# A change to a kernel

A Trainium2 kernel in raw Bass. Each change is traced through the code before it is run; then its result is given, and at the end why.

## The inputs

From the reference program:

~~~python
D_MODEL = 1024
BATCH = 1
SEQ = 256
DEPTH = 2
GRID_W = 64
CTX_LEN = 256
N_EVEN = (DEPTH + 1) // 2
N_ODD = DEPTH // 2
EPS = 1e-6
ROPE_BASE = 10000.0
BLOCK = 128
F_GROUPS = 4
F_GROUP_DIM = 128
F_WIDTH = F_GROUPS * F_GROUP_DIM
MLA_HEADS = 8
MLA_NOPE = 64
MLA_ROPE = 32
MLA_V = 64
MLA_Q_RANK = 384
MLA_KV_RANK = 256
MLA_WIDTH = MLA_HEADS * MLA_V
MLA_SCALE = 1.0 / math.sqrt(MLA_NOPE + MLA_ROPE)
EVEN_SPLITS = (F_WIDTH, F_WIDTH, MLA_Q_RANK, MLA_KV_RANK, MLA_ROPE, MLA_WIDTH)
EVEN_IN = sum(EVEN_SPLITS)
KV_COL0 = 2 * F_WIDTH + MLA_Q_RANK
KV_COL1 = KV_COL0 + MLA_KV_RANK + MLA_ROPE
EVEN_OUT = F_WIDTH + MLA_WIDTH
GQA_HEADS = 16
GQA_KV_HEADS = 4
GQA_GROUP = GQA_HEADS // GQA_KV_HEADS
GQA_HEAD_DIM = 64
WINDOW = 128
GQA_Q = GQA_HEADS * GQA_HEAD_DIM
GQA_KV = GQA_KV_HEADS * GQA_HEAD_DIM
GQA_WIDTH = GQA_Q
GQA_SCALE = 1.0 / math.sqrt(GQA_HEAD_DIM)
ODD_SPLITS = (GQA_Q, GQA_KV, GQA_KV, GQA_WIDTH)
ODD_IN = sum(ODD_SPLITS)
HEAD_DIM = 64
N_BRANCH = 4
def setup_inputs(seed=0):
    out = dict(first_inputs(seed))
    for name, value in second_inputs(seed + 1).items():
        if name != "x":
            out[name + "_2"] = value
    return out
def setup_inputs(seed=0):
    import zlib
    import numpy as np
    out = dict(_drawn_inputs(seed))
    spreads = {}
    factors = {'ctx': 3.235,
     'b_mod': 4.642,
     'norm_g': 8.0,
     'e_q_norm': 8.0,
     'e_w_qb': 4.067,
     'e_kv_norm': 8.0,
     'o_sink': 8.0,
     'b_ada_2': 3.238,
     'pool_scale_2': 24.47,
     'b_up_2': 8.0}
    for name, (base, spread) in spreads.items():
        noise = np.random.default_rng([zlib.crc32(name.encode()), seed]).standard_normal(out[name].shape)
        drawn = base * np.exp(spread * noise) if base else spread * noise
        out[name] = __import__('jax').numpy.asarray(drawn.astype(out[name].dtype))
    for name, factor in factors.items():
        out[name] = (out[name] * factor).astype(out[name].dtype)
    return out
~~~

## The kernel

This version passes the check below. Parts that the changes do not touch are left out, as marked.

~~~python
from contextlib import ExitStack
import concourse.bass as bass
from concourse import mybir
F32 = mybir.dt.float32
F32R = mybir.dt.float32r
I32 = mybir.dt.int32
ALU = mybir.AluOpType
ACT = mybir.ActivationFunctionType
AX_X = mybir.AxisListType.X
P = 128
D = 1024
KD = D // P
N = 256
TC = N // P
TALL = 2 * TC
COLS = 512
# ... lines 17 to 38 left out
R_CB, R_FQ, R_GT, R_UP, R_CW, R_PS, R_N = 0, 6, 10, 42, 74, 80, 82
# ... lines 40 to 48 left out
WSLOTS, WCOLS = 3, 4 * COLS
# ... lines 50 to 78 left out
def first_jobs():
    lo, hi, last = (0, 1, 2, 3), (4, 5, 6, 7), (7,)
    jobs = [(("vec",), last)]
# ... lines 82 to 84 left out
    jobs += [(("xT", k), lo) for k in range(4, KD)] + [(("mod rows", 1, 1), lo)]
# ... lines 86 to 113 left out
    jobs += [(("oxT", n), hi if n < 4 else lo) for n in range(KD)]
# ... lines 115 to 130 left out
def layer_jobs(last=False):
    lo, hi = (0, 1, 2, 3), (4, 5, 6, 7)
    jobs = [(("xT", t, b), hi) for t in range(TC) for b in range(2)] + [(("cols",), (7,))]
# ... lines 134 to 149 left out
        if g == 1:
            jobs += mod_jobs(LAYER_MODS, 0, lo)
    jobs += [(("o", h, t), lo) for h in range(2) for t in range(TC)]
    jobs += mod_jobs(LAYER_MODS, 1, (6,)) + mod_jobs(LAYER_MODS, 2, (7,)) + mod_jobs(LAYER_MODS, 3, lo)
    jobs += [(("x2T", t, b), (4 + 2 * t + b,)) for t in range(TC) for b in range(2)]
# ... lines 155 to 161 stand in the diff
            jobs += mod_jobs(LAYER_MODS, 4, lo) + mod_jobs(LAYER_MODS, 5, lo)
    return jobs
CHUNKS_BESIDE = (2, 2, 2, 2, 2, 2, 2)
def gate_jobs(j, group):
    return [((s, j, i), group) for s in ("gate", "prod") for i in range(2)]
def place_jobs(jobs):
    turn, held, place = {}, [0] * 8, {}
    for name, group in jobs:
        n = turn.get(group, 0)
        turn[group] = n + 1
        bank = group[n % len(group)]
        assert name not in place, name
        place[name] = (bank, held[bank])
        held[bank] += 1
# ... lines 176 to 179 left out
COUNTS = {
# ... lines 181 to 184 left out
    "h_ready": (KD, 0), "h_whole": (KD, 0),
    "max_ready": (3 * MH + GH, 8), "exp_done": (GH, 0), "p_ready": (MH + GH, 8),
    "cols_ready": (0, 1), "angles_ready": (1, 0), "rotary_ready": (1, 0),
    "exponent_ready": (1, 0), "ctanh_done": (1, 0), "rotated": (0, 2), "forget_act": (0, 1), "forget_ready": (0, 1),
    "forget_zero": (2, 0), "masks_ready": (1, 0), "silu_ready": (1, 0), "split_free": (len(FIRST_SPLIT), len(SPLIT_SLABS)),
# ... lines 190 to 196 stand in the diff
        self.layer = layer
        self.last = layer == LAYERS - 1
        self.place = FIRST_PLACE if layer is None else LAST_PLACE if self.last else LAYER_PLACE
        self.mods = FIRST_MODS if layer is None else LAYER_MODS
        self.slabs = FIRST_SLABS if layer is None else LAYER_SLABS
# ... lines 202 to 204 left out
    def at(self, name, n):
        return self.of(*COUNTS[name], n)
    def bank(self, job, n):
        b, i = self.place[job]
        return b, self.of(FIRST_HELD[b], LAYER_HELD[b], i + n)
    def slab(self, name):
        n = self.of(len(FIRST_SLABS), len(LAYER_SLABS), self.slabs.index(name))
        return n % WSLOTS, n // WSLOTS
# ... lines 213 to 226 left out
        self.eng, self.sem, self.n, self.start, self.sec = eng, sem, 0, 0, None
    def section(self, sec, per=0):
        self.sec, self.per = sec, per
        self.start, self.n = self.start + self.n, 0
    def link(self, ins):
        self.n += 1
        ins.then_inc(self.sem, 1)
        self.eng.wait_ge(self.sem, self.sec.of(self.start, self.per, self.n))
def program(nc, t, out):
    ctx = ExitStack()
    with ctx:
        def sb(name, shape, dt=F32, where=ctx):
            return where.enter_context(nc.sbuf_tensor(name, shape, dt))
        def sem(name):
            return ctx.enter_context(nc.semaphore(name))
        bank = [ctx.enter_context(nc.psum_tensor(f"bank{b}", [P, COLS], F32)) for b in range(8)]
# ... lines 243 to 246 left out
        mcol = sb("modulation_columns", [P, 2, 2 * KD])
        mcol2 = sb("modulation_columns_2", [P, 2, KD])
# ... lines 249 to 289 left out
        hhigh_e = sb("even_hT_high", [P, KD, 2 * N], F32R, where=project)
        hlow_e = sb("even_hT_low", [P, KD, 2 * N], F32R, where=project)
# ... lines 292 to 297 left out
        def sums(sec, c, v=0):
# ... lines 299 to 303 left out
        whole_e = C3.rearrange("p (k n) -> p k n", k=KD)
# ... lines 305 to 319 left out
        cpad = bigE[:, P + PE_MODS * D:P + PE_MODS * D + KD * 32].rearrange("p (k n) -> p k n", k=KD)
# ... lines 321 to 330 left out
        hhigh_o = sb("odd_hT_high", [P, KD, 2 * N], F32R, where=odd)
        hlow_o = sb("odd_hT_low", [P, KD, 2 * N], F32R, where=odd)
# ... lines 333 to 335 left out
        oyT = sb("odd_yT", [P, KD, N], where=odd)
# ... lines 337 to 341 left out
        oqT = sb("odd_qT", [P, KD, N], where=odd)
# ... lines 343 to 354 left out
        oflat = xn_o[:, :, :].rearrange("p t n -> p (t n)")
        otanh = oflat[:, 2 * 2 * COLS:3 * 2 * COLS].rearrange("p (b n) -> p b n", b=2)
        otmp = oflat[:, 2 * 2 * COLS:3 * 2 * COLS].rearrange("p (b n) -> p b n", b=2)
        fing = oflat[:, 3 * 2 * COLS:4 * 2 * COLS]
        hyb = ExitStack()
# ... lines 360 to 367 stand in the diff
        lrow = sb("layer_rows", [R_N, P], where=hyb)
        lcol = sb("layer_columns", [P, R_N], where=hyb)
        hcol = sb("halved_gate_bias", [P, 32], where=hyb)
        fbias = sb("forget_bias", [FH, 1], where=hyb)
        wpool = sb("pool_weights", [P, 2, P], where=hyb)
        conv = sb("conv_v", [P, 2, N + LINE // 2], where=hyb)
        pooled = sb("pooledT", [P, 2, N], where=hyb)
        fright = sb("forget_of_keys", [P, FH, N], F32R, where=hyb)
        fleft = sb("forget_of_queries", [P, N], F32R, where=hyb)
# ... lines 377 to 380 left out
        late_high = sb("late_weights_high", [P, WCOLS], F32R, where=late)
        late_low = sb("late_weights_low", [P, WCOLS], F32R, where=late)
        late.close()
        qT = sb("qT", [P, 4, N], where=hyb)
        kT = sb("kT", [P, 4, N], where=hyb)
        vr = sb("v", [P, TC, 8, HD], where=hyb)
        prob = sb("prob", [P, 2, 3 * P], where=hyb)
        probT = sb("probT", [P, 2, 3 * P], where=hyb)
        tanhg = sb("gate_tanh", [P, 2, COLS], where=hyb)
        term = sb("branch_terms", [P, 2, COLS], where=hyb)
        rtmp = sb("rotary_products", [P, 2, 8, 16], where=hyb)
        sb("hidden_filler", [P, 240], where=hyb)
# ... lines 393 to 400 left out
        kH = sb("hybrid_constants", [P, KH_SEL], where=hyb)
        forget = sb("forget", [FH, 4, N], where=hyb)
        hyb.close()
        up_parts = [[v[:, :, :, :].rearrange("p b k n -> p (b k n)") for v in (hhigh, hlow)],
                    [v[:, :] for v in (late_high, late_low)]]
        chh, cc = (term[:, i, :].rearrange("p (m n) -> p m n", m=2) for i in range(2))
        whole = merged
        hdn = merged[:, :, :].rearrange("p (b i) n -> p b i n", b=2)
# ... lines 409 to 430 left out
        S = {name: sem(name) for name in COUNTS}
        def w_slab(name, h, l):
# ... lines 433 to 458 left out
            if name[:2] == "up":
# ... lines 460 to 491 left out
        def _(sp):
# ... lines 493 to 523 left out
            for l in range(LAYERS):
                sec = Section(l)
                for name, h in LAYER_SLABS:
                    if l == 0 and (name, h) == ("in0", 0):
                        load_first_biases()
                    if (name, h) == ("o1", 0):
                        b, n = sec.bank(("PV", 3), 1)
                        sp.wait_ge(free[b], n)
                        for part in range(2):
                            sp.dma_start(up_raw[part].rearrange("p (k n) -> p k n", k=4),
                                         w_slab("up0", part, l)[0]).then_inc(late_in[part], 16)
# ... lines 535 to 542 left out
        def _(pool):
            order = Order(pool, S["pool_order"])
            def mod_start(sec, c):
# ... lines 546 to 548 left out
                w, bias, c0 = mod_source(sec, c)
                for v in range(sec.mods[c][1] if sec.layer is not None or c >= PE_MODS else 0):
                    order.link(pool.memset(sums(sec, c, v), 0.0))
                    pool.dma_start(sums(sec, c, v)[0:1, :], bias[c0:c0 + D].unsqueeze(0)).then_inc(acc_init[b], 16)
# ... lines 553 to 649 left out
        def _(pe):
            sec = Section()
            def start(job):
                b, before = sec.bank(job, 0)
                if sec.layer is not None or before > 0:
                    pe.wait_ge(free[b], before)
                return bank[b]
# ... lines 657 to 662 left out
            def product(*args, **kw):
                return track(pe.matmul(*args, **kw))
            def signal(ins, sem):
                assert ins is last[0]
                if last[1]:
                    owed.append(sem)
# ... lines 669 to 671 left out
            def done(ins, job):
                signal(ins, full[sec.bank(job, 0)[0]])
            def copied(job):
                b, n = sec.bank(job, 1)
                pe.wait_ge(free[b], n)
            def pay_owed(job):
                copied(job)
                o = bank[sec.bank(job, 0)[0]]
                while owed:
                    product(o[:, 0:1], ones, ones[:, 0:1], start=True, stop=True)
# ... lines 682 to 687 left out
            def slab(name, h):
                if name == "up0":
                    pe.wait_ge(S["late_low"], sec.at("late_low", h + 1))
                    return [v.rearrange("p (k n) -> p k n", k=4) for v in up_parts[h]]
                slot, before = sec.slab((name, h))
                if is_in_place(name, h):
                    pe.wait_ge(S["even_low"], EVEN_SPLIT.index((name, h)) + 1)
                    return in_place_view(name, h)
                if is_split(name, h):
                    pe.wait_ge(w_free[slot], before + 1)
                    return split_view(sec, name, h)
                pe.wait_ge(w_full[slot], before * 16 + 16)
                return w_view(sec, name, h)
# ... lines 701 to 703 left out
            def product_of_parts(o, a, b, start, stop, skip_group_check=False):
                product(o, a[0], b[0], start=start, stop=False, skip_group_check=skip_group_check)
                product(o, a[0], b[1], start=False, stop=False, skip_group_check=skip_group_check)
                return product(o, a[1], b[0], start=False, stop=stop, skip_group_check=skip_group_check)
            def multiply(o, a, b, **kw):
                if isinstance(a, list):
                    return product_of_parts(o, a, b, **kw)
                return product(o, a, b, **kw)
            def cut(w, k, c0, n):
                if isinstance(w, list):
                    return [part[:, k, c0:c0 + n] for part in w]
                return w[:, k, c0:c0 + n]
            def used(ins, name, h):
                if is_split(name, h):
                    signal(ins, S["split_free"])
                    return
                if is_in_place(name, h):
                    signal(ins, S["even_free"])
                signal(ins, w_free[sec.slab((name, h))[0]])
            def reduce_part(c, *parts):
# ... lines 724 to 726 left out
                for v in parts or range(streams):
                    if rows:
                        for h in range(2):
                            o = start(("mod", c, v, h))
                            ins = product(o[:, :], ones, sums(sec, c, v)[:, COLS * h:COLS * h + COLS],
                                            start=True, stop=True)
                            done(ins, ("mod", c, v, h))
                    else:
                        o = start(("mod", c)) if v == 0 else bank[sec.bank(("mod", c), 0)[0]]
                        for k in range(KD):
                            ins = product(o[:, v * KD + k:v * KD + k + 1], sums(sec, c, v)[:, P * k:P * k + P],
# ... lines 738 to 742 left out
            def features_out(names, jobs, src, ntok, per, width=P, wait=lambda k: None):
                outs = []
                for h in range(2):
                    w = slab(*names[h])
                    for m in range(len(jobs) * per):
                        if m % per == 0 and h == 0:
                            outs.append(start(jobs[m // per]))
                        o = outs[m // per][0:width, (m % per) * ntok:(m % per + 1) * ntok]
                        for k in range(4):
                            if m == 0:
                                wait(4 * h + k)
                            ins = multiply(o, cut(w, k, m * width, width), src(4 * h + k),
                                            start=(h + k + m % per == 0), stop=(h == 1 and k == 3),
                                            skip_group_check=per > 1)
# ... lines 757 to 762 stand in the diff
                for h in range(nh):
                    between(h)
                    w = slab(*names[h])
                    for i, o in enumerate(outs):
                        for k in range(kn):
                            if i == 0:
                                wait(kn * h + k)
# ... lines 770 to 773 left out
                    used(ins, *names[h])
            def tokens_out_by_tile(names, jobs, src, between=lambda i: None):
                for i, job in enumerate(jobs):
                    o = start(job)
                    for h in range(2):
                        pieces = names[h] in IN_PIECES
                        w = first_piece(*names[h]) if pieces else slab(*names[h])
                        for k in range(4):
                            if pieces and k == 2:
                                slab(*names[h])
# ... lines 784 to 787 left out
                        if i == len(jobs) - 1:
                            used(ins, *names[h])
                    between(i)
            def keep_busy(o, n):
                for _ in range(n):
                    product(o[:, 0:N], ones, kst[:, 0:N], start=True, stop=True)
# ... lines 794 to 807 left out
            def start_rows(*chunks):
                for n in chunks:
# ... lines 810 to 815 left out
                    for k in range(4):
                        ins = product(o[32 * k:32 * k + 32, :], cpad[:, 4 * (q % 2) + k, :], w[:, k, :],
                                      start=(q % 2 == 0), stop=(q % 2 == 1), skip_group_check=True)
# ... lines 819 to 822 left out
            def add_quarters(c, half):
                o = start(("mod", c, half))
                copied(("mod rows", c, half))
                for k in range(4):
                    n0 = COLS * half + P * k
                    ins = product(o[:, 2 * k:2 * k + 2], modrow[:, c, n0:n0 + P], quarters, start=True, stop=True)
# ... lines 829 to 834 left out
            turn_x("xT", xn_e, range(4, KD), TALL)
            def h_e(k):
                return [hhigh_e[:, k, :], hlow_e[:, k, :]]
            def h_e_tokens(k, i):
                return [part[:, k, P * i:P * i + P] for part in (hhigh_e, hlow_e)]
            def h_e_ready(k):
                pe.wait_ge(S["h_ready"], k + 1)
            def both(h):
                return [(h, 0), (h, 1)]
            fin = [start(("fin", m)) for m in range(4)]
            keep_busy(fin[0], 3)
            for half in range(2):
                w = slab("fin", half)
                for k in range(4):
                    h_e_ready(4 * half + k)
                    for m, o in enumerate(fin):
# ... lines 851 to 869 left out
            for g in range(5):
                if g < 4:
                    o = start(("f1", g))
                    for s in range(2):
                        for part in range(2):
                            ch = KE_CH + P * part
                            ins = product(o[:, P * s:P * s + P], fT[:, g, s, P * part + 1:P * part + P + 1],
                                          kE[:, ch:ch + P], start=(part == 0), stop=(part == 1),
                                          skip_group_check=True)
# ... lines 879 to 881 left out
                if g > 0:
                    copied(("f1", g - 1))
                    o = start(("f2", g - 1))
                    for s in range(2):
                        for part in range(2):
                            seq = KE_SEQ + N * part
                            ins = product(o[:, N * s:N * s + N], dft1[:, (g - 1) % 2, s, P * part:P * part + P],
                                          kE[:, seq:seq + N], start=(part == 0), stop=(part == 1),
                                          skip_group_check=True)
# ... lines 891 to 931 left out
            for h in range(MH + 2):
# ... lines 933 to 946 left out
                if h >= 3 and h % 2 == 1:
# ... lines 948 to 960 left out
                    for kb in range(TC):
                        for j in range(2):
                            r, a = HD * j, 2 * g + j
                            ins = product(pv[r:r + HD, N:2 * N], ev[:, TC + kb, NOPE * a:NOPE * a + NOPE],
                                          probT_e[:, j, 2, N * kb:N * kb + N], start=(kb == 0), stop=(kb == 1),
                                          skip_group_check=True)
# ... lines 967 to 981 left out
            tokens_out(both("eout0"), [("eout", 0, i) for i in range(TALL)], eyT_tokens, COLS,
                       wait=lambda k: copied(("PV", k - 4)) if k >= 4 else None)
# ... lines 984 to 996 left out
            def h_split(stream):
                def wait(k):
                    if k % 2 == 0:
                        pe.wait_ge(S["u_ready"], 4 * stream + k // 2 + 1)
                return wait
# ... lines 1002 to 1006 left out
            tokens_out(both("oq0"), [("oq", 0, i) for i in range(TC)], h_tokens, COLS, wait=h_split(0),
                       between=turn_context)
            tokens_out(both("oq1"), [("oq", 1, i) for i in range(TC)], h_tokens, COLS)
            tokens_out(both("okv"), [("okv", i) for i in range(TALL)], h_tokens, COLS, wait=h_split(1))
# ... lines 1011 to 1030 left out
            for g in range(2):
                features_out(both(f"og{g}"), [("og", 2 * g), ("og", 2 * g + 1)],
                             lambda k: [hhigh_o[:, k, 0:N], hlow_o[:, k, 0:N]], N, 2,
                             wait=turn_first if g == 1 else lambda k: None)
# ... lines 1035 to 1037 left out
            def first_pairs(i, o):
                for k in range(4):
                    copied(("OPV", k))
                    ins = multiply(o[:, :], oyT_tokens(k, i), cut(slab("oout0", 0), k, 0, COLS),
                                   start=(k == 0), stop=False)
                if i == TC - 1:
                    used(ins, "oout0", 0)
            for p in range(GPAIRS + 2):
                if p < GPAIRS:
# ... lines 1047 to 1050 left out
                    for (i, j), o in tiles.items():
                        r = HD * j
                        product(o[:, :], oqT[r:r + HD, p, P * i:P * i + P], okT[r:r + HD, g, :],
                                  start=True, stop=True)
                    for j in range(2):
                        for i in range(TC):
                            o, other = tiles[i, j], P * (1 - i)
                            ins = product(o[:, other:other + P], masks[:, 0, :], masks[:, 1 + i, :],
                                            start=False, stop=True, skip_group_check=True)
                            done(ins, ("OS", p, i, j))
                if p >= 2:
# ... lines 1062 to 1067 left out
                    if p == GPAIRS + 1:
                        oout.append(start(("oout", 0, 1)))
# ... lines 1070 to 1073 left out
                    for kb in range(TALL):
                        for j in range(2):
                            r = HD * j
                            ins = product(pv[r:r + HD, 0:N], ov[:, kb, HD * g:HD * g + HD],
# ... lines 1078 to 1101 left out
            w = slab("oout0", 1)
            for i, o in enumerate(oout):
                for k in range(4, KD):
                    if i == 0:
                        copied(("OPV", k))
                    ins = multiply(o[:, :], oyT_tokens(k, i), cut(w, k - 4, 0, COLS), start=False, stop=(k == KD - 1))
                done(ins, ("oout", 0, i))
            used(ins, "oout0", 1)
            tokens_out_by_tile(both("oout1"), [("oout", 1, i) for i in range(TC)], oyT_tokens)
            def columns_of_sums(c, o, ks):
                for k in ks:
                    ins = product(o[:, k:k + 1], sums(sec, c)[:, P * k:P * k + P], ones[:, 0:1], start=True, stop=True)
                return ins
            def columns_and_constants(c, idle, after):
                slot, before = sec.chunk(c, 3)
                pe.wait_ge(m_free[slot], before + 1)
                o = start(("mod", c))
                columns_of_sums(c, o, range(4))
                keep_busy(idle, 1)
                ins = columns_of_sums(c, o, range(4, KD))
                done(ins, ("mod", c))
                signal(ins, S["acc_used"])
                keep_busy(idle, after)
            copied(("OPT", GPAIRS - 1, 1, 1))
            columns_and_constants(7, bank[sec.bank(("OPT", GPAIRS - 1, 1, 1), 0)[0]], 1)
# ... lines 1127 to 1132 stand in the diff
                        if k % 2 == 0:
                            pe.wait_ge(S["u_ready"], sec.at("u_ready", 4 * n + k // 2 + 1))
                    return wait
                def turn_tile(tt, name="xT", n0=0):
                    pe.wait_ge(S["xn_ready"], sec.at("xn_ready", n0 + tt + 1))
# ... lines 1138 to 1142 left out
                def first_tile(o, tt, h, ks=range(4)):
                    w = slab("in2", h)
                    copied(("xT", tt, h))
                    for k in ks:
                        ins = product(o[:, :], whole[:, 4 * h + k, P * tt:P * tt + P], w[:, k, :],
# ... lines 1148 to 1150 left out
                    if tt == TC - 1:
                        used(ins, "in2", h)
# ... lines 1153 to 1165 left out
                def mixed_tile(name, parts, wait=lambda k: None):
                    outs = [start(p[0]) for p in parts]
                    for h in range(2):
                        w = slab(name, h)
                        for (job, c0, n, tok), o in zip(parts, outs):
                            for m in range(2):
                                for k in range(4):
                                    first, final = h + k == 0, h == 1 and k == 3
                                    if m == 0 and c0 == 0:
                                        wait(4 * h + k)
                                    if tok:
                                        ins = multiply(o[:, n * m:n * m + n], ui(4 * h + k, m), cut(w, k, c0, n),
                                                        start=first and m == 0, stop=final, skip_group_check=True)
                                    else:
                                        ins = multiply(o[:, N * m:N * m + N], cut(w, k, c0 + P * m, P),
                                                        u(4 * h + k), start=first and m == 0, stop=final,
                                                        skip_group_check=True)
                            if h == 1:
                                done(ins, job)
                        used(ins, name, h)
# ... lines 1186 to 1190 left out
                for h in range(2):
                    w = slab("forget", h)
# ... lines 1193 to 1197 left out
                    used(ins, "forget", h)
# ... lines 1199 to 1208 left out
                for m in range(2):
                    o = start(("poolT", m))
                    for g in range(2):
                        for i in range(TC):
                            c = HD * (2 * m + g)
                            ins = product(o[HD * g:HD * g + HD, 0:N], pin[:, i, c:c + HD],
                                            poolm[:, i, 2 * m + g, :], start=(i == 0), stop=(i == TC - 1))
                    done(ins, ("poolT", m))
                def mix_pools():
# ... lines 1218 to 1221 left out
                    for m in range(2):
                        ins = product(o[:, N * m:N * m + N], wpool[:, m, :], pooled[:, m, :], start=True, stop=True)
# ... lines 1224 to 1240 left out
                def gate_tile(j):
                    features_out(both(f"gate{j}"), [("gate", j, 0), ("gate", j, 1)], u, N, 2,
                                 wait=lambda k: between_halves(j, k))
# ... lines 1244 to 1260 left out
                for g in range(8):
                    if g < 4:
# ... lines 1263 to 1265 left out
                        tiles = [start(("S", g, j)) for j in range(2)]
                        for i in range(TC):
                            c, n = P * i, P * (i + 1)
                            for j, o in enumerate(tiles):
                                r = HD * j
                                product(o[:, c:c + n], qT[r:r + HD, g, P * i:P * i + P], kT[r:r + HD, g, 0:n],
                                          start=(i == 0), stop=True, skip_group_check=True)
                        if g == 2:
                            pe.wait_ge(S["forget_ready"], sec.at("forget_ready", 1))
                        for j, o in enumerate(tiles):
                            for i in range(TC):
                                c, n = P * i, P * (i + 1)
                                if g >= 2:
                                    f = 2 * (g - 2) + j
                                    product(o[:, c:c + n], fleft[0:FROWS, P * i:P * i + P], fright[0:FROWS, f, 0:n],
                                              start=False, stop=True, skip_group_check=True)
                                ins = product(o[:, c + n - P:c + n], masks[:, 0, :], masks[:, 1, :], start=False,
                                                stop=True, skip_group_check=True)
# ... lines 1284 to 1296 left out
                tokens_out(both("o0"), [("o", 0, i) for i in range(TC)], ui, COLS, wait=u_split(1))
                tokens_out_by_tile(both("o1"), [("o", 1, i) for i in range(TC)], ui)
                def sums_of_second():
# ... lines 1300 to 1304 left out
                    def row(h):
                        ins = product(rows[h][:, :], ones, sums(sec, 3)[:, COLS * h:COLS * h + COLS],
# ... lines 1307 to 1312 left out
                    ins = columns_of_sums(1, o, range(4, KD))
# ... lines 1314 to 1319 left out
                    ins = columns_of_sums(2, o, range(4, KD))
# ... lines 1321 to 1325 left out
                keep_busy(start(("up", 0, 0)), 3)
                def up_of_tile(o, tt, ks):
                    for k in ks:
                        if k == 6:
                            pe.wait_ge(S["late_low"], sec.at("late_low", 3))
                        if k % 4 == 0:
                            pe.wait_ge(S["u_ready"], sec.at("u_ready", 8 + 2 * tt + k // 4 + 1))
                        ins = multiply(o[:, :], ui(k, tt), cut(slab("up0", k // 4), k % 4, 0, COLS),
                                       start=(k == 0), stop=(k == KD - 1))
                    if KD - 1 in ks:
                        done(ins, ("upt", tt))
                def turn_up(outs, tt):
                    copied(("upt", tt))
                    for i, o in enumerate(outs):
# ... lines 1340 to 1342 left out
                        if tt == TC - 1:
                            done(ins, ("up", 0, i))
# ... lines 1345 to 1347 left out
                up_of_tile(o, 0, range(4, KD))
                o = start(("upt", 1))
                up_of_tile(o, 1, range(4))
                firsts_up = [start(("up", 0, i)) for i in range(2)]
                turn_up(firsts_up, 0)
                up_of_tile(o, 1, range(4, KD))
                def finish_first(k):
                    if k == 3:
# ... lines 1356 to 1363 stand in the diff
                        d = j - 1
                        pe.wait_ge(S["hdn_ready"], sec.at("hdn_ready", d + 1))
                        def down_part(w, s, i, h):
                            for k in range(2):
                                if d == 7 and s == 1 and k == 1:
                                    slab("down7", 1)
                                hid = [part[:, d % 2, 2 * s + k, P * i:P * i + P] for part in (hhigh, hlow)]
                                ins = multiply(downs[i, h][:, :], hid, cut(w, k, COLS * h, COLS),
                                                start=(d + s + k == 0), stop=(d == 7 and s + k == 2))
                            return ins
                        if d < 7:
                            for s in range(2):
                                w = slab(f"down{d}", s)
# ... lines 1377 to 1379 left out
                                used(ins, f"down{d}", s)
                        else:
                            if sec.last:
                                copied(("up", 7, 0))
                                keep_busy(bank[sec.bank(("up", 7, 0), 0)[0]], 2)
                            for i in range(TC):
                                for h, s in ((0, 0), (1, 0), (0, 1), (1, 1)):
                                    w = first_piece("down7", 1) if s == 1 else slab("down7", 0)
                                    ins = down_part(w, s, i, h)
                                    if s == 1:
                                        done(ins, ("down", i, h))
                                    if i + h == 2:
                                        used(ins, "down7", s)
# ... lines 1393 to 1401 stand in the diff
            order = Order(act, S["act_order"])
            order.section(sec)
            def ready(job):
                b, n = sec.bank(job, 1)
                act.wait_ge(full[b], n)
                return bank[b]
            def release(ins, job):
                ins.then_inc(free[sec.bank(job, 0)[0]], 1)
# ... lines 1410 to 1423 left out
            def copied(job):
                b, n = sec.bank(job, 1)
                act.wait_ge(free[b], n)
            def high_part(name, h):
                slot, before = sec.slab((name, h))
# ... lines 1429 to 1440 left out
            def high(*names):
# ... lines 1442 to 1446 left out
            def modulate_stream(v):
                for n in range(4 * v, 4 * v + 4):
# ... lines 1449 to 1451 left out
                    for j in range(2):
                        k = 2 * (n % 4) + j
                        ins = act.activation(whole_o(n)[:, j, :], o[:, N * j:N * j + N], ACT.Identity,
                                             bias=mcol[:, 0, v * KD + k:v * KD + k + 1],
                                             scale=mcol[:, 1, v * KD + k:v * KD + k + 1])
                    release(ins, ("oxT", n))
# ... lines 1458 to 1462 left out
            def gate_rows(c, dst, scale=1.0, parts=(0,)):
                for v in parts:
                    for h in range(2):
                        o = ready(("mod", c, v, h))
                        ins = act.activation(dst[v][:, COLS * h:COLS * h + COLS], o[:, :], ACT.Copy, scale=scale)
                        release(ins, ("mod", c, v, h))
            def copy_out(job, dst, src, scale=1.0):
                release(act.activation(dst, src, ACT.Copy, scale=scale), job)
            def high_e(name, h):
                slot, before = sec.slab((name, h))
# ... lines 1473 to 1504 left out
            act.wait_ge(S["h_ready"], KD)
# ... lines 1506 to 1600 left out
            for p in range(GPAIRS + 1):
                b = p % 2
                for j in range(2):
                    if p < GPAIRS:
# ... lines 1605 to 1612 left out
                        act.activation(esink[:, b, TC * j:TC * j + TC], negmax[:, b, TC * j:TC * j + TC], ACT.Exp,
                                       bias=sink[:, 0, h:h + 1]).then_inc(S["exp_done"], 1)
# ... lines 1615 to 1624 left out
            def load_rows(l):
                act.dma_start(lrow[R_CB:R_FQ, :], rows_of(l, t["b_in_2"], BW, 3 * BW)).then_inc(lrow_in, 16)
                act.dma_start(lrow[R_FQ:R_GT, :], rows_of(l, t["b_in_2"], 7 * BW, 2 * BW)).then_inc(lrow_in, 16)
                act.dma_start(lrow[R_GT:R_UP, :], rows_of(l, t["b_in_2"], GATE0, 4 * D)).then_inc(lrow_in, 16)
                act.dma_start(lrow[R_UP:R_CW, :], rows_of(l, t["b_up_2"], 0, DFF)).then_inc(lrow_in, 16)
# ... lines 1630 to 1671 left out
            for l in range(LAYERS):
                sec = Section(l)
                order.section(sec)
                def modulate_block(name, tt, b, cols):
                    o = ready((name, tt, b))
                    for n in range(4):
                        k = 4 * b + n
                        ins = act.activation(whole[:, k, P * tt:P * tt + P], o[:, P * n:P * n + P], ACT.Identity,
                                             bias=cols[:, 0, k:k + 1], scale=cols[:, 1, k:k + 1])
# ... lines 1681 to 1697 left out
                def add_columns(job, dst, row):
                    o = ready(job)
                    for m in range(2):
                        ins = act.activation(dst[:, m, :], o[:, N * m:N * m + N], ACT.Identity,
                                             bias=lcol[:, row + m:row + m + 1])
                    release(ins, job)
# ... lines 1704 to 1708 left out
                high("in4", "forget")
# ... lines 1710 to 1719 left out
                act.activation(forget[:, 0, :], o[0:FH, 0:N], ACT.Identity, bias=fbias[:, 0:1])
                ins = act.activation(forget[:, 1, :], o[0:FH, 0:N], ACT.Abs, bias=fbias[:, 0:1])
                release(ins, ("forget",))
# ... lines 1723 to 1729 left out
                act.activation(forget[:, 3, :], forget[:, 2, :], ACT.Ln, bias=1.0).then_inc(S["forget_act"], 1)
                def gate_tanh(j):
                    for i in range(2):
# ... lines 1733 to 1737 left out
                        for m in range(2):
                            c = 4 * j + 2 * i + m
                            ins = act.activation(tanhg[:, i, N * m:N * m + N], o[:, N * m:N * m + N], ACT.Tanh,
                                                 bias=hcol[:, c:c + 1], scale=0.5)
                        release(ins, ("gate", j, i))
                def high_late(h):
                    act.wait_ge(late_in[h], l * 16 + 16)
                    act.activation(up_parts[h][0], up_raw[h], ACT.Copy).then_inc(S["late_high"], 1)
                for g in range(8):
                    if g < 4:
                        for j in range(2):
                            o = ready(("S", g, j))
                            act.wait_ge(S["max_ready"], sec.at("max_ready", 2 * g + j + 1))
                            for i in range(TC):
                                c, n = P * i, P * (i + 1)
                                ins = act.activation(prob[:, j, c:c + n], o[:, c:c + n], ACT.Exp,
                                                     bias=negmax[:, j, i:i + 1], accum_out=esum[:, j, i:i + 1])
                            release(ins, ("S", g, j))
# ... lines 1756 to 1776 left out
                high("up1")
# ... lines 1778 to 1785 left out
                load_norm(l, 2)
                copied(("o", 1, 1))
                gate_rows(3, [grow1])
                for tt in range(TC):
                    copy_out(("upt", tt), tanhg[:, tt, :], ready(("upt", tt))[:, :])
# ... lines 1791 to 1803 stand in the diff
                        load_rows(l + 1)
                        load_biases(l + 1)
                        load_pools(l + 1)
                if not sec.last:
                    squares_of_tile(sec, 3, 0)
                    normal_tile(sec, 0, 6)
        @block.vector
        def _(dve):
# ... lines 1812 to 1815 left out
            def ready(job):
                b, n = sec.bank(job, 1)
                dve.wait_ge(full[b], n)
                return bank[b]
            def release(ins, job):
                ins.then_inc(free[sec.bank(job, 0)[0]], 1)
            def copied(job):
                b, n = sec.bank(job, 1)
                dve.wait_ge(free[b], n)
            def gemv(c, q):
# ... lines 1826 to 1833 left out
                for k in range(2):
                    for v in range(streams):
                        a = sums(sec, c, v)
                        col = (V_C + 8 * v if first_block else V_C2) + 2 * q + k
                        ins = dve.scalar_tensor_tensor(out=a, in0=w[:, k, :], scalar=ccol[:, col:col + 1], in1=a,
                                                       op0=ALU.mult, op1=ALU.add)
# ... lines 1840 to 1844 left out
            def rsqrt(m, n, mean_square, eps=RMS_EPS):
                v = nwt[:, 0, 0:n]
                if mean_square:
                    link(dve.tensor_tensor(v, mv[:, 0:n, 0], mv[:, 0:n, 0], ALU.mult))
                    ins = dve.scalar_tensor_tensor(out=v, in0=mv[:, 0:n, 1], scalar=eps, in1=v,
                                                   op0=ALU.add, op1=ALU.add)
                else:
                    ins = dve.tensor_scalar(v, mv[:, 0:n, 1], eps, None, ALU.add)
# ... lines 1853 to 1855 left out
            def statistics(i, parts):
                for j, p in enumerate(parts):
                    ins = dve.bn_stats(stat[:, i, 6 * j:6 * j + 6], p)
                link(ins)
                return dve.bn_aggr(mv[:, i, :], stat[:, i, 0:6 * len(parts)])
            def mod_columns(c, dst, scale, gains=None):
                _, streams, _ = sec.mods[c]
                o = ready(("mod", c))
                for v in range(streams):
                    src, d = o[:, KD * v:KD * v + KD], dst[:, scale, KD * v:KD * v + KD]
                    if not scale:
                        ins = dve.tensor_copy(d, src)
                    elif gains is None:
                        ins = dve.tensor_scalar(d, src, 1.0, None, ALU.add)
                    else:
                        ins = dve.scalar_tensor_tensor(out=d, in0=src, scalar=1.0, in1=gains, op0=ALU.add,
                                                       op1=ALU.mult)
                release(ins, ("mod", c))
            def start_columns(c, h):
                o = ready(("mod", c, h))
                cols = mcol[:, c, :].rearrange("p (v k) -> p v k", v=2)[:, :, 4 * h:4 * h + 4]
                k0 = V_BM + KD * c + 4 * h
                bias = vcol[:, k0:k0 + 4].unsqueeze(1).broadcast_to([P, 2, 4])
                ins = dve.tensor_tensor(cols, o[:, 0:8].rearrange("p (k v) -> p v k", v=2), bias, ALU.add)
                if c == 1:
                    link(ins)
                    gains = vcol[:, V_NG + 4 * h:V_NG + 4 * h + 4]
                    for v in range(2):
                        ins = dve.scalar_tensor_tensor(out=cols[:, v, :], in0=cols[:, v, :], scalar=1.0, in1=gains,
                                                       op0=ALU.add, op1=ALU.mult)
                release(ins, ("mod", c, h))
            def low_e(name, h):
                n = EVEN_SPLIT.index((name, h))
                dve.wait_ge(S["even_high"], n + 1)
                slot, _ = sec.slab((name, h))
# ... lines 1891 to 1944 left out
            def low(name, *parts):
# ... lines 1946 to 2078 left out
                    dve.tensor_reduce(negmax[:, b, 2:4], ready(("S", h, 2))[:, :].rearrange("p (i n) -> p i n", i=2),
                                      AX_X, ALU.max, negate=True).then_inc(S["max_ready"], 1)
# ... lines 2081 to 2240 left out
            for l in range(LAYERS):
# ... lines 2242 to 2272 left out
                def rotary_tile(i):
                    add_rows(("mqk", i), mqk[:, i:i + 1, :], 1, 1, COLS)
                    copied(("mqk", i))
                    part = mqk[:, i, :].rearrange("p (h n) -> p h n", h=8)[:, :, 0:16].rearrange(
# ... lines 2277 to 2286 left out
                dve.tensor_scalar(hcol[:, :], lcol[:, R_GT:R_UP], 0.5, None, ALU.mult).then_inc(S["cols_ready"], 1)
# ... lines 2288 to 2366 left out
                for g in range(8):
# ... lines 2368 to 2378 left out
                    def values_out(a):
                        o = ready(("PV", a))
                        release(dve.tensor_copy(yT[:, 2 + a // 2, a % 2, :], o[:, 0:N]), ("PV", a))
                    if 1 <= g <= 3:
                        values_out(g - 1)
                    if g < 7:
                        low(f"gate{g + 1}", 0)
                        if g == 4:
                            values_out(3)
                        low(f"gate{g + 1}", 1)
                    else:
                        low("o0", 0)
# ... lines 2391 to 2399 left out
                low("o0", 1)
# ... lines 2401 to 2403 left out
                def low_late(h, c0, n):
                    hi, lo = (v[:, c0:c0 + n] for v in up_parts[h])
                    dve.wait_ge(S["late_high"], sec.at("late_high", h + 1))
                    dve.tensor_tensor(lo, up_raw[h][:, c0:c0 + n], hi.bitcast(F32), ALU.subtract
                                      ).then_inc(S["late_low"], 1)
                low("o1", 0)
                low_late(0, 0, WCOLS)
                low_late(1, 0, WCOLS // 2)
                low("o1", 1)
                def halves_of_tile(job, i, h):
                    cols = slice(COLS * h, COLS * h + COLS)
# ... lines 2415 to 2418 left out
                def scaled(i, m, sum_out=None):
                    y = inverse(m, i)
                    return dve.scalar_tensor_tensor(out=x[:, i, :], in0=x[:, i, :], scalar=y, in1=lnrow[:, 1, :],
                                                    op0=ALU.mult, op1=ALU.add, accum_out=sum_out)
# ... lines 2423 to 2458 left out
                for b in range(2):
                    split_block("x2T", 1, b)
                low("up1")
                if not sec.last:
                    gemv(4, 0)
# ... lines 2464 to 2472 stand in the diff
                        low(f"up{j + 1}" if j < 7 else "down7")
                    if not sec.last and j < 7:
                        gemv(4 + (j + 1) // 4, (j + 1) % 4)
                copied(("mod", 3, 0, 1))
                dve.wait_ge(ln_in, l * 64 + 64)
# ... lines 2478 to 2534 left out
def kernel(**inputs):
# ... lines 2536 to 2541 left out
    for name, a in [(n, inputs[n]) for n in _INS] + list(tables().items()):
        a = _np.ascontiguousarray(a)
        arrays[f"in_{name}_dram"] = a
        args[name] = nc.dram_tensor(f"in_{name}_dram", a.shape, _mybir.dt.from_np(a.dtype), kind="ExternalInput").ap()
# ... lines 2546 to 2549 left out
~~~

## The check

Each version is built for the chip and then run in the instruction-level simulator with its race detector on. The run must end, and the outputs must be finite and agree with the reference within bounds. A version can fail by a data race, a semaphore race, a deadlock, NaN or inf, wrong values, a read of memory that it has not written, or a refusal by the build. The simulator fills memory that was never written with NaN and refuses most reads of bytes that still belong to an earlier tile. The race detector takes semaphore waits and drains, with what follows from them, as order. Queue order serves between TensorE's matmuls and transposes, except in the row-tile case below; on another engine it does not order a compute instruction's write after an earlier compute instruction's read, whatever the distance. It also counts as data races, when nothing orders them, two engines on one PSUM bank and 32-partition quadrant, reads included; two matmuls from different row tiles of one tiling mode into one bank and quadrant; and two Pool instructions in which different Q7 cores both read or both write the same 16 partitions, the cores being counted from each operand's start partition. A wait on an engine's compute instruction covers its earlier compute instructions. Most reads of SBUF or PSUM bytes last written under another tensor's name are refused, padding included.

## Change 1, to the kernel above

~~~diff
--- before.py
+++ after.py
@@ -155,7 +155,7 @@
     jobs += [(("upt", t), (4 + t,)) for t in range(TC)]
     for j in range(9):
         if j < 8:
-            jobs += [(("up", j, i), lo) for i in range(2)]
+            jobs += [(("up", j, i), lo) for i in range(2 if j == 0 else 4)]
         if j == 1:
             jobs += [(("down", t, h), (4 + 2 * t + h,)) for t in range(TC) for h in range(2)]
         if j == 8 and not last:
@@ -190,7 +190,7 @@
     "piece_high": (0, len(IN_PIECES)), "piece_low": (0, len(IN_PIECES)),
     "high_ready": (len(FIRST_SPLIT), len(SPLIT_SLABS)), "u_ready": (KD, 12),
     "affine": (2, 4), "squares": (2, 4), "var_ready": (9, 4), "root_ready": (11, 8), "ctx_squares": (1, 0), "tile_out": (0, 0), "conv_ready": (0, 1), "merged": (0, 12), "sel_ready": (0, 1), "hdn_ready": (0, 8),
-    "late_high": (0, 2), "late_low": (0, 3),
+    "late_high": (0, 2), "late_low": (0, 3), "up_terms": (0, 4 * 7),
 }
 class Section:
     def __init__(self, layer=None):
@@ -360,8 +360,8 @@
         xn = sb("xn", [P, TC, D], where=hyb)
         whigh = sb("weights_high", [P, SSLOTS, WCOLS], F32R, where=hyb)
         wlow = sb("weights_low", [P, SSLOTS, WCOLS], F32R, where=hyb)
-        uhigh = sb("uT_high", [P, KD, N], F32R, where=hyb)
-        ulow = sb("uT_low", [P, KD, N], F32R, where=hyb)
+        uparts = sb("uT_parts", [P, KD, 2, N], F32R, where=hyb)
+        uhigh, ulow = (uparts[:, :, part, :] for part in range(2))
         merged = sb("mergedT", [P, KD, N], where=hyb)
         lnrow = sb("norm_rows", [P, 2, D], where=hyb)
         brow = sb("bias_rows", [P, 5, BW], where=hyb)
@@ -757,6 +757,24 @@
                         if h == 1 and m % per == per - 1:
                             done(ins, jobs[m // per])
                     used(ins, *names[h])
+            def features_of_parts(names, jobs, parts, high_of, wait=lambda k: None):
+                outs = []
+                for h in range(2):
+                    high, low = slab(*names[h])
+                    for m, job in enumerate(jobs):
+                        if h == 0:
+                            outs.append(start(job))
+                        for k in range(4):
+                            if m == 0:
+                                wait(4 * h + k)
+                            c = slice(P * m, P * m + P)
+                            product(outs[m][:, :], high[:, k, c], parts(4 * h + k), start=(h + k == 0), stop=False,
+                                    skip_group_check=True)
+                            ins = product(outs[m][:, 0:N], low[:, k, c], high_of(4 * h + k), start=False,
+                                          stop=(h == 1 and k == 3), skip_group_check=True)
+                        if h == 1:
+                            done(ins, job)
+                    used(ins, *names[h])
             def tokens_out(names, jobs, src, width, c0=0, kn=4, wait=lambda k: None, between=lambda h: None):
                 outs = [start(j) for j in jobs]
                 nh = len(names)
@@ -1127,6 +1145,8 @@
             for l in range(LAYERS):
                 sec = Section(l)
                 u = lambda k: [uhigh[:, k, :], ulow[:, k, :]]
+                u_pair = lambda k: uparts[:, k, :, :].rearrange("p s n -> p (s n)")
+                u_high = lambda k: uhigh[:, k, :]
                 ui = lambda k, i: [uhigh[:, k, P * i:P * i + P], ulow[:, k, P * i:P * i + P]]
                 def u_split(n):
                     def wait(k):
@@ -1356,8 +1376,8 @@
                         turn_up(firsts_up, 1)
                 for j in range(9):
                     if 1 <= j < 8:
-                        features_out(both(f"up{j}"), [("up", j, 0), ("up", j, 1)], u, N, 2,
-                                     wait=finish_first if j == 1 else lambda k: None)
+                        features_of_parts(both(f"up{j}"), [("up", j, m) for m in range(4)], u_pair, u_high,
+                                          wait=finish_first if j == 1 else lambda k: None)
                     if j == 1:
                         downs = {(i, h): start(("down", i, h)) for i in range(TC) for h in range(2)}
                     if j >= 1:
@@ -1393,9 +1413,9 @@
                 if sec.last:
                     pay_owed(("down", 1, 1))
                 else:
-                    copied(("up", 7, 1))
+                    copied(("up", 7, 3))
                     for c in (4, 5):
-                        columns_and_constants(c, bank[sec.bank(("up", 7, 1), 0)[0]], 1)
+                        columns_and_constants(c, bank[sec.bank(("up", 7, 3), 0)[0]], 1)
         @block.scalar
         def _(act):
             sec = Section()
@@ -1791,13 +1811,18 @@
                 for j in range(8):
                     if j > 0:
                         high(f"down{j - 1}")
-                    for i in range(2):
+                    for i in range(2 if j == 0 else 0):
                         o = ready(("up", j, i))
                         for m in range(2):
                             c = R_UP + 4 * j + 2 * i + m
                             ins = act.activation(hdn[:, j % 2, 2 * i + m, :], o[:, N * m:N * m + N], ACT.Relu,
                                                  bias=lcol[:, c:c + 1])
                         release(ins, ("up", j, i))
+                    for m in range(4 if j > 0 else 0):
+                        o = ready(("up", j, m))
+                        c = R_UP + 4 * j + m
+                        act.activation(hdn[:, j % 2, m, :], o[:, 0:N], ACT.Identity, bias=lcol[:, c:c + 1]
+                                       ).then_inc(S["up_terms"], 1)
                     if j > 0:
                         high(f"up{j + 1}" if j < 7 else "down7")
                     if j == 2 and not sec.last:
@@ -2464,9 +2489,19 @@
                 for j in range(8):
                     if j > 0:
                         low(f"down{j - 1}")
-                    copied(("up", j, 1))
                     hid, hi, lo = (v[:, j % 2, :, :] for v in (hdn, hhigh, hlow))
-                    link(dve.tensor_tensor(hid, hid, hid, ALU.mult))
+                    if j == 0:
+                        copied(("up", 0, 1))
+                        link(dve.tensor_tensor(hid, hid, hid, ALU.mult))
+                    else:
+                        for m in range(4):
+                            o = ready(("up", j, m))
+                            dve.wait_ge(S["up_terms"], sec.at("up_terms", 4 * (j - 1) + m + 1))
+                            ins = dve.tensor_tensor(hid[:, m, :], hid[:, m, :], o[:, N:2 * N], ALU.add)
+                            release(ins, ("up", j, m))
+                        copied(("up", j, 3))
+                        link(dve.scalar_tensor_tensor(out=hid, in0=hid, scalar=0.0, in1=hid, op0=ALU.max,
+                                                      op1=ALU.mult))
                     link(dve.tensor_copy(hi, hid))
                     dve.tensor_tensor(lo, hid, hi.bitcast(F32), ALU.subtract).then_inc(S["hdn_ready"], 1)
                     if j > 0:
~~~

### Trace

1. Hunks in order.
   - `layer_jobs`: `up` jobs become 2 for j=0 and 4 for j=1..7, in the `lo` banks 0..3.
   - `COUNTS`: adds `up_terms` with (0, 28).
   - Buffers: `uT_high` and `uT_low` become one `uT_parts` [P, 8, 2, 256], with strided views `uhigh` and `ulow`.
   - PE: adds `features_of_parts`, `u_pair` and `u_high`, used for j=1..7. The end-of-layer wait and idle bank move to `("up", 7, 3)`.
   - ACT: j=0 is unchanged. For j>0 there are four Identity activations on columns 0:N, each with an `up_terms` increment and no bank release.
   - DVE: j>0 gets four adds of o[:, N:2N] that release the banks, then max and multiply in one instruction.

2. Arithmetic. The first product writes `outs[m][:, :]`, 512 fp32 columns or exactly one bank, from `high[:, k, c]` and `parts(...)`. The pair is uhigh in 0:256 and ulow in 256:512. The second adds low·uhigh into 0:256. The two halves sum to high·uhigh + low·uhigh + high·ulow, the same three terms as `product_of_parts`. ACT adds the bias once, on the first half. DVE computes max(x,0)·x, which equals relu(x)². Row index `R_UP + 4*j + m` equals the old 4j+2i+m. Values agree.

3. Written bits. Only h=0, k=0 has start=True, on the whole bank. The Trainium skill's PSUM page says such a matmul clears the bank's bits, then sets those it writes. All 512 columns are written, so the later start=False products accumulate. Does columns N:2N lacking a `stop=True` matter? The PSUM page says last_mm has no observable effect, and `skip_group_check=True` stands on every product here. What the builder does with an unclosed half is not printed, so a small doubt remains.

4. Banks, first trips. Let up(0,0) and up(0,1) take banks a and a+1 (mod 4). Then up(1,0..3) take a+2, a+3, a and a+1. Could PE block at up(1,2), before up(0,·) is finished? At h=0, m=0 the wait callback runs for k=0..3, and at k=3 `finish_first` runs `turn_up(firsts_up, 1)`, which does `done(("up", 0, i))`. That precedes `start(("up", 1, 2))`. ACT then reads up(0,0) and up(0,1) and releases them without needing up(1,·): its `high("down0")` comes in iteration 1. The start is satisfied.

5. Banks, middle trip j=4. up(4,m) reuses the bank of up(3,m) or of another up(3,·), since four consecutive turns cover all four. It waits for DVE's add of trip 3. That add needs full of up(3,·), `up_terms`, and `low("down2")` before it. Is there a cycle? PE's up4 slab already needs DVE's `low("up4")`, issued in trip 3 after `hdn_ready`, hence after those adds. The new wait is implied by an old one, so no new cycle arises. For j=7 the same relation holds with `low("up7")` in trip 6.

6. Deferred signals. In `features_of_parts` at h=1, m=3, `done(ins, job)` comes first and `used(ins, ...)` becomes owed until the next product. The replaced function had the same tail order. At h=0 `used` carries its increment itself. The `assert ins is last[0]` holds, because `ins` is the most recent product each time. The next product is in down j-1, behind `hdn_ready` ≥ j, which comes from DVE's trip j-1. That trip does not need the owed release of up j's second half: its slab work after `hdn_ready` is after the increment.

7. Two engines on one bank. ACT reads o[:, 0:N] and DVE reads o[:, N:2N] of the same bank and quadrants, which would be a conflict if unordered. DVE first waits `up_terms` ≥ 4(j-1)+m+1. The increment is attached to the activation reading that bank. At j=1, m=0 the value is 1; at j=7, m=3 it is 28, the per-layer total. Layer l adds 28l through `sec.at`. DVE's release follows that wait, so PE's next overwrite is ordered behind both reads.

8. `free[b]` is now raised by DVE for these jobs and by ACT for others. Could increments swap? Each holder's release follows its full, which follows PE's start waiting on the previous holder's free. The increments on a bank form a chain, and `up_terms` has only ACT as raiser.

9. `hdn` hazards. ACT's write at j into slot j%2 must follow DVE's use at j-2. It waits full of up(j,m). PE issued that after down j-2, which waited `hdn_ready` ≥ j-1, and that increment sits on DVE's last read of the slot. DVE's writes to `hhigh` and `hlow` at j must follow PE's down j-2 reads; `ready(("up", j, 0))` is a later PE instruction than those, and the TensorE page says matmuls complete in program order.

10. DVE read after write. The max-multiply reads four in-place adds. `copied(("up", j, 3))` waits on the increment of the fourth, and a wait on an engine's compute instruction covers its earlier compute instructions. The following copy is linked. Links per trip: two before (multiply, copy) and two now. The adds take one PSUM input and one SBUF input, legal on VectorE. The max-multiply has two SBUF inputs starting at partition 0, so no quadrant difference.

11. The u layout. Bytes: 8·2·256·4 = 16384 per partition, equal to the two old tensors. `uparts[:, k, :, :]` merges (s n) contiguously because s steps 256. Slices `uhigh[:, k, P*i:...]` keep unit inner steps. The hidden code that writes `uhigh` and `ulow` is left out; nothing printed flattens them. By j=1 `up_of_tile` on tile 1 has waited `u_ready` up to 8+2+1+1 = 12, so both tiles' splits exist before `u_pair` reads all 512 columns.

12. Layer end. lo gets 30 `up` jobs instead of 16, so mod 4 and mod 5 shift by two banks; `place_jobs` recomputes the counts. The idle bank is that of up(7,3), one turn before mod 4 and two before mod 5, so distinct from both, and `copied(("up", 7, 3))` precedes its use. In the last layer `copied(("up", 7, 0))` now waits for DVE's release, which is due before `hdn_ready` 8, already waited for. Hidden lines naming other `up` jobs cannot be checked.

13. Weighing. No printed line gives a fault. The riskiest new access is DVE's read of o[:, N:2N] in the bank ACT reads, closed by `dve.wait_ge(S["up_terms"], ...)`. Residual doubt lies in the missing stop on half the bank and in unseen users of `uhigh`. The forecast is that the version should pass.

Verdict before the run: it passes the check (chance of passing: 87 in 100).

### Result

The version passed the check. It also gave the right result on a Trainium2 chip.

## Why change 1 passed

A near version failed with a data race:

~~~text
PsumBankConflict: PSUM bank conflict (core 0): DVE READ(bank2) and the earlier PE WRITE(bank2) both use PSUM bank 2, partitions 0-31, and nothing orders them: the earlier instruction is PE instruction #4173 and engine DVE is only synchronized with PE instructions through #4172.
Prior Instruction I-5696 :  PE Matmult out=[dt.float32@bank2_set:[[512, 128], [1, 256]]] in=[dt.float32@constants_set:[[714, 128], [1, 256]], dt.float32@constants_set+128:[[714, 128], [1, 128]]] start_tensor_calc=True stop_tensor_calc=True tile_size=(128, 128) tile_position=(0, 0)  update:S[acc_used]++1
[cut]
~~~

From that version to this one:

~~~diff
--- before.py
+++ after.py
@@ -1414,7 +1414,7 @@
                     pay_owed(("down", 1, 1))
                 else:
-                    copied(("up", 7, 1))
+                    copied(("up", 7, 3))
                     for c in (4, 5):
-                        columns_and_constants(c, bank[sec.bank(("up", 7, 1), 0)[0]], 1)
+                        columns_and_constants(c, bank[sec.bank(("up", 7, 3), 0)[0]], 1)
         @block.scalar
         def _(act):
~~~

The place most easily broken is the end of a layer that is not the last. `columns_and_constants(c, idle, after)` signals `("mod", c)` full and then runs `keep_busy(idle, after)`, so `idle` must not be the bank DVE is about to read. Each j from 1 to 7 now takes four `lo` turns. `up(7,3)` is therefore the last `up` turn. If mods 4 and 5 take one turn each (`mod_jobs` is left out), they sit one and two turns later, on other banks. `("up", 7, 3)` keeps the filler apart.

With `("up", 7, 1)`, two turns earlier, `idle` is four turns before mod 5, which is the same bank. The message fits: a PE Matmult writes `[1, 256]` of bank2 from constants, as `product(o[:, 0:N], ones, kst[:, 0:N], ...)` does. It carries the deferred `S[acc_used]++1`. DVE is synchronized only through #4172, one instruction before it. The reader is likely `mod_columns` for mod 5. Before the change, `up(7,1)` was itself the last `up` turn, which protected the same lines.

The rule, two engines on one bank and quadrant unordered, comes from the message and the PSUM page. The near version on a chip: not run.

The trace in hindsight. Step 12 closed the place where the near version broke: the idle bank is "one turn before mod 4 and two before mod 5", with `copied` ahead of its use. Its counts hold: 2 + 28 = 30 jobs against 16, a shift of 14, two banks modulo 4. It rests on the left-out `mod_jobs` for one turn per mod. Step 13 named the `up_terms` wait as the riskiest access instead; that wait, recounted in step 7 as 1 at first and 28 at last, also holds. The values 12 for `u_ready`, 8 for `hdn_ready` and 16384 bytes recount correctly. The pass settles the doubts over the missing stop on columns N:2N (steps 3 and 13) and over unseen users of `uhigh` and `ulow` (steps 11 and 13).

To carry over. When a change alters how many jobs rotate over a group of PSUM banks, recompute the bank of every job named as scratch for filler matmuls, and check it against the banks another engine reads at that point.
